# A change to a kernel

A Trainium2 kernel in raw Bass. Each change is traced through the code before it is run; then its result is given, and at the end why.

## The inputs

From the reference program:

~~~python
D_MODEL = 2048
BATCH = 1
SEQ = 256
DEPTH = 2
N_MIXERS = 2
N_LAYERS_A = (DEPTH + 1) // 2
N_LAYERS_B = DEPTH // 2
DSA_PATTERNS = ((128, 1), (512, 4), (2048, 16))
DSA_GROUPS = len(DSA_PATTERNS)
DSA_HEADS = 16
DSA_HEAD_DIM = 128
DSA_WIDTH = DSA_HEADS * DSA_HEAD_DIM
DSA_BLOCK = 128
DSA_IN = 3 * DSA_GROUPS * DSA_WIDTH + DSA_WIDTH
MLA_HEADS = 16
MLA_Q_RANK = 512
MLA_KV_RANK = 512
MLA_NOPE = 128
MLA_ROPE = 64
MLA_V = 128
MLA_WIDTH = MLA_HEADS * MLA_V
MLA_IN = MLA_Q_RANK + MLA_KV_RANK + MLA_ROPE + MLA_WIDTH
MLA_QBLOCK = 128
ROPE_THETA = 10000.0
RMS_EPS = 1e-6
LN_EPS = 1e-5
DEEPNORM_ALPHA = (2 * DEPTH) ** 0.25
DEEPNORM_BETA = (8 * DEPTH) ** -0.25
CHUNK = 64
EPS = 1e-6
NEG = -1e30
CONV_K = 4
HD_A = 128
W_A = D_MODEL // 2
H_A = W_A // HD_A
LOOKBACK = 8
BAND = (LOOKBACK + 1) * CHUNK
REL_MAX = 256
H_B = 4
W_B = D_MODEL // 2
HD_B = W_B // H_B
FORGET_BIAS = 3.0
W_C = D_MODEL // 2
N_BLK_C = 8
BLK_C = W_C // N_BLK_C
C_RG = 8.0
HD_D = 128
def setup_inputs(seed=0):
    out = dict(first_inputs(seed))
    for name, value in second_inputs(seed + 1).items():
        if name != "x":
            out[name + "_2"] = value
    return out
def setup_inputs(seed=0):
    import zlib
    import numpy as np
    out = dict(_drawn_inputs(seed))
    spreads = {}
    factors = {'mla_q_norm': 8.0,
     'mla_kv_norm': 8.0,
     'ev_qn_gain_2': 8.0,
     'ev_kn_gain_2': 8.0,
     'ev_rel_bias_2': 4.734,
     'od_conv_c_b_2': 4.293,
     'od_gate_b_2': 6.961,
     'od_onorm_2': 3.558}
    for name, (base, spread) in spreads.items():
        noise = np.random.default_rng([zlib.crc32(name.encode()), seed]).standard_normal(out[name].shape)
        drawn = base * np.exp(spread * noise) if base else spread * noise
        out[name] = jnp.asarray(drawn.astype(out[name].dtype))
    for name, factor in factors.items():
        out[name] = (out[name] * factor).astype(out[name].dtype)
    return out
~~~

## The kernel

This version passes the check below. Parts that the changes do not touch are left out, as marked.

~~~python
from contextlib import ExitStack
import math
import numpy as np
import concourse.bass as bass
import concourse.mybir as mybir
F32 = mybir.dt.float32
F32R = mybir.dt.float32r
I32 = mybir.dt.int32
ALU = mybir.AluOpType
ACT = mybir.ActivationFunctionType
AX = mybir.AxisListType
P = 128
D = 2048
S = 256
TB = S // P
KT = D // P
N = 512
# ... lines 18 to 26 left out
AHEAD = 3
# ... lines 28 to 34 left out
class Marks:
    def __init__(self, sem, names):
        self.sem, self.n, self.names = sem, 0, []
        for name in names.split():
            name, _, k = name.partition("*")
            self.names += [f"{name}{i}" for i in range(int(k))] if k else [name]
        self.place = {name: i for i, name in enumerate(self.names)}
        assert len(self.place) == len(self.names)
    def up(self, name):
        assert self.names[self.n % len(self.names)] == name, (name, self.names[self.n % len(self.names)])
        self.n += 1
        return self.sem, 1
    def at(self, turn, name):
        return self.sem, turn * len(self.names) + self.place[name] + 1
    def all(self, turns):
        return self.sem, turns * len(self.names)
def run(side):
    for _ in side:
        pass
def turns(n):
    for _ in range(n):
# ... lines 56 to 64 left out
    to = steps()
    return lambda step: to(step * (4, 6)[lane] // 3)
def beside(side, at, more):
    n = 0
    while n < at:
        next(side, None)
# ... lines 71 to 74 left out
def lanes(gates, delta, lru, gated):
# ... lines 76 to 79 left out
    while any(lane):
        for side in lane:
            if side and tick >= side[0][0] and next(side[0][1], "over") == "over":
# ... lines 83 to 86 left out
    for side in sides:
# ... lines 88 to 91 left out
def both(a, b):
    more = True
    while more:
        more = next(a, "over") != "over"
        if next(b, "over") != "over":
# ... lines 97 to 99 left out
def paced(side, n):
    for _ in side:
        for _ in range(n):
            yield
def bc(ap, dim, n):
    u = ap.unsqueeze(dim)
    shape = list(u.shape)
# ... lines 107 to 112 left out
def build_program(nc, a, out, layers=(0, 1, 2, 3)):
    assert tuple(layers) == (0, 1, 2, 3)
    ctx = ExitStack()
    with ctx:
# ... lines 117 to 120 left out
        def sem(name):
            return ctx.enter_context(nc.semaphore(name))
        raw = sb("raw", [P, 4, 4, N])
        whi = sb("whi", [P, 4, 2, N], F32R)
        wlo = sb("wlo", [P, 4, 2, N], F32R)
        xx = sb("xx", [P, 2, KT, S], F32R)
        xh, xl = xx[:, 0], xx[:, 1]
# ... lines 128 to 142 left out
        ps = ctx.enter_context(nc.psum_tensor("ps", [P, 8, N], F32))
        class Carve:
            def __init__(self, at=0):
                self.at = at
            def __call__(self, *shape):
                n = int(np.prod(shape))
                ap = work[:, self.at:self.at + n]
                self.at += n
                assert self.at <= WORK, self.at
                if len(shape) > 1:
                    names = "abcd"[:len(shape)]
                    ap = ap.rearrange(f"p ({' '.join(names)}) -> p {' '.join(names)}", **dict(zip(names, shape)))
                return ap
        raw_in = [sem(f"raw_in{j}") for j in range(4)]
        hi_done, lo_done, half_done = sem("hi_done"), sem("lo_done"), sem("half_done")
        x_in = [sem(f"x_in{q}") for q in range(4)]
        rows_in = [sem(f"rows_in{q}") for q in range(4)]
        first_in = [sem(f"first_in{h}") for h in range(4)]
        x_out = [sem(f"x_out{q}") for q in range(5)]
        vec_in, tab_in = sem("vec_in"), [sem("pos_in"), sem("inv_in")]
        ln_in, l2_in, l3_in = [sem("lng_in"), sem("lnb_in")], [sem("relb_in"), sem("ifb_in")], \
            [sem("gw_in"), sem("alog_in"), sem("dtb_in"), sem("onorm_in")]
        const = marks("const", "zero ident ones nhalf")
        setup_d = marks("setup_d", "zero vec")
        setup_p = marks("setup_p", "vec")
        rope_d = marks("rope_d", "pos ang*2 k0 k1 r*3 lim rc gt sub end")
        rope_a, rope_p = marks("rope_a", "raw tab"), marks("rope_p", "tab")
        m0_g = marks("m0_g", "iota zero first0 first1 band0 band1 same1 same2")
        m0_d = marks("m0_d", "bits0 low0 high0 bits1 low1 high1")
        xt_p, xt_a, xt_d = marks("xt_p", "t"), marks("xt_a", "hi"), marks("xt_d", "lo")
        yt_p, yt_a, yt_d = marks("yt_p", "t"), marks("yt_a", "hi"), marks("yt_d", "lo")
# ... lines 174 to 190 left out
        ct_p, ct_a, ct_d = marks("ct_p", "t"), marks("ct_a", "hi"), marks("ct_d", "lo")
# ... lines 192 to 206 left out
        c3_d = marks("c3_d", "neg min relu sp sp1 sp2 sp4 gb xor b0 l0 b1 l1 b2 l2 b3 l3 b4 l4 b5 l5 b6 l6 diag")
        c3_a = marks("c3_a", "exp ln")
        dg_a = marks("dg_a", "rows read tanh al exp ln")
        dg_d = marks("dg_d", "rows beta dt neg min relu sp gg rg dec*2 dcol")
# ... lines 211 to 307 left out
        class L3:
# ... lines 309 to 314 left out
            sp, sp1, sp2, tmp8, hgb = c(8), c(8), c(8), c(8), c(16)
# ... lines 316 to 342 left out
        places, at = {}, 0
        for name, _, n in rows:
# ... lines 345 to 366 left out
        def by_block(w, c0, j):
            return N, [(lambda r, s=s: block_half(r[:, 2 * s:2 * s + 2]),
                        w[(8 * j + 4 * s) * P:(8 * j + 4 * s + 4) * P, c0:c0 + HALF].rearrange("(t p) n -> p t n", p=P))
                       for s in range(2)]
        def block_half(v):
            return flat(v).rearrange("p (t n) -> p t n", n=HALF)
# ... lines 373 to 383 left out
        def few_high(h, n):
            return flat(whi[:, h % 4])[:, 0:16 * low_at(n)].rearrange("p (t n) -> p t n", t=8)[:, :, 0:n]
        def few_low(h, n):
            return flat(whi[:, h % 4])[:, 0:16 * low_at(n)].rearrange("p (t n) -> p t n", t=8)[:, :, low_at(n):low_at(n) + n]
        def few_both(h, n):
            return flat(whi[:, h % 4])[:, 0:16 * low_at(n)].rearrange("p (t n) -> p t n", t=8)[:, :, 0:low_at(n) + n]
# ... lines 390 to 413 left out
        def weights():
            for pair in range(8):
                cols = [pair * HALF + (3 * g + t) * D for g, t in L0.BLOCKS]
                for c in cols[0:6]:
                    yield from (by_block(L0.w, c, j) for j in range(2))
                for n in (6, 8):
                    yield from (by_columns(L0.w, cols[n:n + 2], j) for j in range(4))
            yield from last_weights(L0.w_out, 0)
            yield from (by_rows(L1.w, 0, N, j) for j in range(4))
            yield all_rows(L1.w, 1024, 64)
            for c0 in (512, *(1088 + N * s for s in range(4))):
                yield from (by_rows(L1.w, c0, N, j) for j in range(4))
            for quad in range(4):
                for p in range(2):
                    yield by_heads(L1.wq, 2 * quad + p, L1.QH)
                    yield by_heads(L1.wkv, 2 * quad + p, L1.KH)
            yield from last_weights(L1.w_out, 1)
            for pair in range(4):
                for t in (0, 2):
                    cols = [pair * HALF + t * L2.W, pair * HALF + (t + 1) * L2.W]
                    yield from (by_columns(L2.w, cols, j) for j in range(4))
                    if pair + t == 0:
                        yield all_rows(L2.w, 9 * L2.W, 8)
            for s in range(2):
                yield from (by_rows(L2.w, 8 * L2.W + s * N, N, j) for j in range(4))
            for head in range(4):
                for t in (4, 6):
                    cols = [head * HALF + t * L2.W, head * HALF + (t + 1) * L2.W]
                    yield from (by_columns(L2.w, cols, j) for j in range(4))
            yield from last_weights(L2.w_out, 2)
            yield all_rows(L3.w, 6 * L3.W, 16)
            for c0 in (0, N):
                yield from (by_rows(L3.w, c0, N, j) for j in range(4))
            for half in range(2):
                for pair in (2 * half, 2 * half + 1):
                    cols = [pair * HALF + 2 * L3.W, pair * HALF + 3 * L3.W]
                    yield from (by_columns(L3.w, cols, j) for j in range(4))
                    if pair == 2 * half:
                        yield from (by_rows(L3.w, 4 * L3.W + half * N, N, j) for j in range(4))
            for c0 in (L3.W, L3.W + N, 5 * L3.W, 5 * L3.W + N):
                yield from (by_rows(L3.w, c0, N, j) for j in range(4))
            yield from last_weights(L3.w_out, 3)
        nothing = iter(())
        widths = [n for n, _ in weights()]
        loaded = [0] * 4
# ... lines 459 to 471 stand in the diff
                if u >= 4:
                    sp.wait_ge(lo_done, 2 * (u - 4) + 2)
                for dst, src in halves:
                    sp.dma_start(dst(raw[:, u % 4]), src).then_inc(raw_in[u % 4], 16)
                if u == 3:
                    sp.dma_start(small[:, 8:8 + TB].bitcast(I32), a["positions"][0].rearrange("(p t) -> p t", t=TB),
                                 allow_slow_non_contiguous=True).then_inc(tab_in[0], 16)
                    sp.dma_start(L0.inv, row(a["inv_freq"], 96)).then_inc(tab_in[1], 16)
                if u == 8:
                    sp.wait_ge(*setup_d.at(0, "zero"))
                    for name, src, n in rows:
                        g, o = places[name] // P, places[name] % P
                        sp.dma_start(vrows[o:o + n, g, :], src).then_inc(vec_in, 16)
                if u in ROWS_AT:
                    q = ROWS_AT.index(u)
                    sp.wait_ge(*xt_p.at(7, "t"))
                    sp.dma_start(x[:, :, q * N:(q + 1) * N],
                                 a["x"][0].rearrange("(t p) d -> p t d", p=P)[:, :, q * N:(q + 1) * N]).then_inc(rows_in[q], 16)
            out_rows = out[0].rearrange("(t p) d -> p t d", p=P)
            for q in range(3):
                sp.wait_ge(*add_d.at(3, f"add{q}"))
                sp.dma_start(out_rows[:, :, q * N:(q + 1) * N], x[:, :, q * N:(q + 1) * N]).then_inc(x_out[q], 16)
            for tb in range(TB):
                sp.wait_ge(*add_d.at(3, f"add{3 + tb}"))
                sp.dma_start(out_rows[:, tb, 3 * N:D], x[:, tb, 3 * N:D]).then_inc(x_out[3 + tb], 16)
            for n in range(5):
                sp.wait_ge(x_out[n], 16)
        def tensor(pe):
            half = [0]
            def unit(side, k0, n, bank, start, stop, fine=False, then=None):
                for s in range(2):
                    h = half[0]
                    pe.wait_ge(lo_done, h + 1)
                    for l in range(2):
                        k = k0 + 2 * s + l
                        hi, lo = whi[:, h % 4, l, 0:n], wlo[:, h % 4, l, 0:n]
                        for tb in range(TB):
                            o = ps[:, bank + tb, 0:n]
                            pe.matmul(o, xh[:, k, tokens[tb]], hi, start=start and s + l == 0, stop=False)
                            pe.matmul(o, xh[:, k, tokens[tb]], lo, start=False, stop=False)
                            m = pe.matmul(o, xl[:, k, tokens[tb]], hi, start=False, stop=stop and s + l == 2)
                            if l == 1 and tb == TB - 1:
                                m.then_inc(half_done, 1)
                            elif fine or tb == TB - 1:
                                next(side, None)
                    half[0] += 1
                    if fine:
                        next(side, None)
                    if s == 1 and then is not None:
# ... lines 521 to 534 stand in the diff
                                cols = slice(c * P, (c + 1) * P)
                                if k:
                                    pe.matmul(ps[:, bank + c, 0:S], lo[:, t, cols], xh[:, k, :], start=False, stop=False)
# ... lines 538 to 545 stand in the diff
                        half[0] += 1
                        next(side, None)
            def few_columns(side, n, bank, layer=None, between=None):
                for s in range(2):
                    h = half[0]
                    pe.wait_ge(lo_done, h + 1)
                    both_, hi = few_both(h, n), few_high(h, n)
                    for t in range(8):
                        k = 8 * s + t
                        if layer is not None and k % 2 == 0:
                            pe.wait_ge(*xt_d.at(8 * layer + k // 2, "lo"))
                        if k:
                            pe.matmul(ps[0:n, bank, 0:S], hi[:, t], xl[:, k, :], start=False, stop=False)
                        m = pe.matmul(ps[0:low_at(n) + n, bank, 0:S], both_[:, t], xh[:, k, :], start=k == 0, stop=k == KT - 1)
                        if k == 0:
                            m = pe.matmul(ps[0:n, bank, 0:S], hi[:, t], xl[:, k, :], start=False, stop=False)
                        if t == 7:
                            m.then_inc(half_done, 1)
                        if t % 2:
                            next(side, None)
# ... lines 566 to 571 left out
            def four(bank, src):
                for i in range(4):
                    m = pe.transpose(ps[:, bank, i * P:(i + 1) * P], src(i // 2, i % 2), ident[:, :])
                return m
            def keep_warm(n, bank):
                for _ in range(n):
                    pe.matmul(ps[:, bank, 0:P], ident[:, :], ident[:, :], start=True, stop=True)
            def turn_x(layer, groups=range(8)):
                for g in groups:
                    if layer in (1, 2) or g % 2 == 0:
                        pe.wait_ge(*x_there(layer, g))
                    if g >= 4:
                        pe.wait_ge(*xt_d.at(8 * layer + g - 4, "lo"))
                    four(4 + g % 4, lambda l, tb: x[:, tb, (2 * g + l) * P:(2 * g + l + 1) * P]).then_inc(*xt_p.up("t"))
            def first_slab(layer):
                keep_warm(14, 7)
                turn_x(layer, (0,))
                keep_warm(6, 7)
                for g in range(8):
                    h = half[0]
                    pe.wait_ge(*xt_d.at(8 * layer + g, "lo"))
                    pe.wait_ge(lo_done, h + 1)
                    for l in range(2):
                        k = 2 * g + l
                        hi, lo = whi[:, h % 4, l], wlo[:, h % 4, l]
                        for tb in range(TB):
                            o = ps[:, tb, :]
                            pe.matmul(o, xh[:, k, tokens[tb]], hi, start=k == 0, stop=False)
                            pe.matmul(o, xh[:, k, tokens[tb]], lo, start=False, stop=False)
                            m = pe.matmul(o, xl[:, k, tokens[tb]], hi, start=False, stop=k == KT - 1)
                        if k == 0:
                            turn_x(layer, (1,))
                    m.then_inc(half_done, 1)
                    half[0] += 1
                    if g < 6:
                        turn_x(layer, (g + 2,))
            def turning_x(layer):
                def then(j):
                    return (lambda: turn_x(layer, (2 * j, 2 * j + 1))) if j < 3 else None
# ... lines 611 to 617 left out
            def turning_y(layer, ready):
                def then(j):
                    def turn():
                        for i in (2 * j, 2 * j + 1):
                            if i < EARLY[layer]:
                                if i >= 2:
                                    pe.wait_ge(*yt_d.at(8 * layer + i - 2, "lo"))
# ... lines 625 to 627 left out
            def last_unit(k0, bank):
                for tb in range(TB):
                    for s in range(2):
                        h = half[0] + s
                        pe.wait_ge(lo_done, h + 1)
                        for l in range(2):
                            k = k0 + 2 * s + l
                            hi, lo = whi[:, h % 4, l], wlo[:, h % 4, l]
                            o = ps[:, bank + tb, :]
                            pe.matmul(o, xh[:, k, tokens[tb]], hi, start=False, stop=False)
                            pe.matmul(o, xh[:, k, tokens[tb]], lo, start=False, stop=False)
                            m = pe.matmul(o, xl[:, k, tokens[tb]], hi, start=False, stop=s + l == 2)
                        if tb:
                            m.then_inc(half_done, 1)
# ... lines 642 to 644 left out
            def last_product(layer, side, free, rest, ended, fine=False):
# ... lines 646 to 652 left out
                pe.wait_ge(*yt_d.at(8 * layer + EARLY[layer] - 1, "lo"))
                for u, (s, m) in enumerate(LAST_UNITS):
                    if u < 3 or u == 6:
                        pe.wait_ge(*yt_d.at(8 * layer + 2 * m + 1, "lo"))
# ... lines 657 to 659 left out
                for s in range(2):
                    pe.wait_ge(*add_d.at(layer, f"add{s}"))
                    if s == 0:
                        project(nothing, N, out_bank(s), fine=fine)
                        continue
# ... lines 665 to 681 left out
            def tables():
# ... lines 683 to 687 left out
                pe.wait_ge(*rope_a.at(0, "raw"))
                for n, v in enumerate((L0.cosr, L0.sinr)):
# ... lines 690 to 695 left out
            def heads0(pair):
                yield
                for hh in range(2):
# ... lines 699 to 709 left out
                    def pv():
                        for tb in range(TB):
                            for b, (g, kb) in enumerate(((0, 0), (0, 1), (1, tb), (2, tb))):
# ... lines 713 to 715 left out
                    if hh == 0:
                        pe.wait_ge(*p0_d.at(pair, "r5"))
                    yield from attend(2 * pair + hh, scores, turned, pv, 3, hh == 1)
            def beside0(pair, tables_):
                return beside(paced(heads0(pair - 1), 3) if pair else tables_, 54, paced(rope0(pair), 3))
# ... lines 721 to 728 stand in the diff
                    if s >= 2:
                        pe.wait_ge(*s0_d.at(pair, f"sum{s - 2}"))
                    elif pair:
                        pe.wait_ge(*e0_a.at(pair - 1, f"out{6 + s}"))
                    if s < 6:
# ... lines 734 to 738 left out
            last_product(0, heads0(7), [yt_d.at(5, "lo"), e0_a.all(8)], [], [hd_d.at(15, "fin")])
            def norms():
                pe.wait_ge(*rope_a.at(0, "raw"))
                for n, v in enumerate((cosb, sinb)):
# ... lines 743 to 746 left out
            def unit_of_heads(side, kind):
                for s in range(2):
                    h = half[0]
                    pe.wait_ge(lo_done, h + 1)
                    for l in range(2):
                        k = 4 * kind + 2 * s + l
                        first, last = s + l == 0, s + l == 2
                        for g in range(2 if kind else 3):
                            o = ps[:, 2 * kind + g // 2, g % 2 * S:(g % 2 + 1) * S]
                            hi, lo = whi[:, h % 4, l, g * P:(g + 1) * P], wlo[:, h % 4, l, g * P:(g + 1) * P]
                            pe.matmul(o, hi, xh[:, k, :], start=first and g != 1, stop=False)
                            pe.matmul(o, lo, xh[:, k, :], start=False, stop=False)
                            m = pe.matmul(o, hi, xl[:, k, :], start=False, stop=last and g != 0)
                        if kind:
                            hi, lo = whi[:, h % 4, l, S:N], wlo[:, h % 4, l, S:N]
                            for tb in range(TB):
                                o = ps[:, 3, tb * S:(tb + 1) * S]
                                pe.matmul(o, xh[:, k, tokens[tb]], hi, start=first and tb == 0, stop=False)
                                pe.matmul(o, xh[:, k, tokens[tb]], lo, start=False, stop=False)
                                m = pe.matmul(o, xl[:, k, tokens[tb]], hi, start=False, stop=last and tb == 1)
                        if l == 1:
                            m.then_inc(half_done, 1)
                        else:
                            next(side, None)
                    half[0] += 1
                    next(side, None)
            def attention1(quad):
# ... lines 774 to 776 left out
                for hh in range(4):
                    def scores():
                        for tb, (o, n) in enumerate(((0, P), (P, S))):
# ... lines 780 to 801 left out
            def turning_c(s):
                def turn():
                    pe.wait_ge(*la_d.at(0, "norm"))
                    pe.wait_ge(*la_a.at(0, "rows"))
                    for g in range(2):
                        if s:
                            pe.wait_ge(*ct_d.at(g, "lo"))
                        four(4 + g, lambda l, tb: L1.cc[:, s, tb, (2 * g + l) * P:(2 * g + l + 1) * P]).then_inc(*ct_p.up("t"))
                return turn if s < 2 else None
            def early_y():
                yield from turns(3)
                for i in range(4):
                    if i:
                        pe.wait_ge(*yt_d.at(8 + i - 1, "lo"))
# ... lines 816 to 823 left out
            for quad in range(4):
                side = nothing
                if quad:
                    side = attention1(quad - 1)
                    next(side)
                    next(side)
                    if quad == 3:
                        side = both(side, early_y())
                for p in range(2):
                    for kind in range(2):
                        if p or quad:
                            pe.wait_ge(*e1_a.at(quad - 1 + p, f"out{2 * (1 - p) + kind}"))
                        else:
                            pe.wait_ge(*g1_a.at(2 + kind, "tanh"))
                            pe.wait_ge(*ct_d.at(1 + 2 * kind, "lo"))
# ... lines 839 to 842 left out
            def attention2(pair):
# ... lines 844 to 851 left out
                for hh in range(2):
                    def scores():
                        for tb, (o, n) in enumerate(((0, P), (P, S))):
# ... lines 855 to 869 left out
            def gate_vectors():
# ... lines 871 to 875 left out
                for name, src, o in (("rli", L2.li, 0), ("rlf", L2.lf, S)):
                    pe.transpose(ps[0:4, 7, o:o + P], src[:, 0], ident[:, :])
                    pe.transpose(ps[0:4, 7, o + P:o + S], src[:, 1], ident[:, :]).then_inc(*mg_p.up(name))
                yield from turns(5)
                pe.wait_ge(*mg_d.at(0, "e"))
                for name, src, o in (("acol", L2.ra, 0), ("ecol", L2.rb, 8)):
                    pe.transpose(ps[:, 7, o:o + 4], src[0:4, 0:P], ident[0:4, 0:4])
                    pe.transpose(ps[:, 7, o + 4:o + 8], src[0:4, P:S], ident[0:4, 0:4]).then_inc(*mg_p.up(name))
# ... lines 884 to 959 left out
            def delta(pair):
# ... lines 961 to 978 left out
                for n, m_ in enumerate((v.M, v.Mt)):
# ... lines 980 to 1067 left out
            pe.wait_ge(*xt_d.at(8 * 3 + 4, "lo"))
            few_columns(nothing, 16, Q, 3, between=lambda: turn_x(3, (6, 7)))
            side = lanes(delta_gates, delta, lru, lambda n: nothing)
            free = [add_d.at(2, "add2"), add_d.at(2, "add4"), x3_a.at(0, "x"), x3_a.at(1, "x"), qk3_a.at(0, "qk"), v3_a.at(0, "v"), qk3_a.at(1, "qk"),
                    qk3_a.at(2, "qk"), v3_a.at(1, "v"), qk3_a.at(3, "qk"), z3_d.at(0, "z"), z3_d.at(1, "z")]
            for n in range(12):
                pe.wait_ge(*free[n])
                project(side, N, 2 * (n % 2), fine=True,
                        then=turning_y(3, [[z3_d.at(2, "z")], [], [], [], [z3_d.at(2, "mul")], []]) if n == 11 else None)
# ... lines 1077 to 1085 stand in the diff
                else:
                    act.wait_ge(raw_in[u % 4], loaded[u + 4])
                if h >= 4:
                    act.wait_ge(half_done, h - 3)
                n = widths[u]
                act.copy(whi[:, h % 4, :, 0:n] if n > FEW else few_high(h, n),
                         whole_half(raw[:, u % 4, 2 * (h % 2):2 * (h % 2) + 2], n)).then_inc(hi_done, 1)
            def unit_of_heads(side, then):
                next(side, None)
                split(half[0] + AHEAD)
                half[0] += 1
                next(side, None)
                split(half[0] + AHEAD)
                next(side, None)
                half[0] += 1
                then()
                next(side, None)
            def unit(side, fine=False, then=None):
                for s in range(2):
                    for step in range(3 if fine else 1):
                        if step == (1 if fine else 0):
                            split(half[0] + AHEAD)
                        next(side, None)
                    half[0] += 1
                    if fine:
                        next(side, None)
                    if s == 1 and then is not None:
                        then()
                    if not fine:
                        next(side, None)
            def few_columns(side, between=None):
                for s in range(2):
                    split(half[0] + AHEAD)
                    for _ in range(4):
                        next(side, None)
# ... lines 1121 to 1126 left out
            def turn_x(layer, groups=range(8)):
                for g in groups:
                    act.wait_ge(*xt_p.at(8 * layer + g, "t"))
                    if layer < 2:
                        m = act.copy(xh[:, 2 * g:2 * g + 2, :], ps[:, 4 + g % 4, :].rearrange("p (l t) -> p l t", l=2))
                    else:
                        for l in range(2):
                            k = 2 * g + l
                            m = act.activation(xh[:, k, :], ps[:, 4 + g % 4, l * S:(l + 1) * S], ACT.Copy,
                                               scale=vcol(GAINS[layer], 1, k))
                    m.then_inc(*xt_a.up("hi"))
            def turning_x(layer):
                def then(j):
                    return (lambda: turn_x(layer, (2 * j, 2 * j + 1))) if j < 3 else None
                return then
            def turn_y(layer, i):
                place, bank = y_place(layer, i)
                act.wait_ge(*yt_p.at(8 * layer + i, "t"))
                act.copy(in_order(layer, xh, place), turned_back(layer, bank)).then_inc(*yt_a.up("hi"))
# ... lines 1146 to 1165 left out
            def first_slab(layer):
# ... lines 1167 to 1171 left out
                turn_x(layer, (0,))
# ... lines 1173 to 1176 left out
                turn_x(layer, (1,))
                normalise(3, 1).then_inc(*ln_a.up("q2"))
                for g in range(8):
                    split(half[0] + AHEAD)
                    half[0] += 1
                    if g < 6:
                        turn_x(layer, (g + 2,))
            def attend(h, parts, scale, pt, tbank, gap, last):
                mx, nb, den, rden = head_scales(h)
                act.wait_ge(*hd_d.at(h, "nb"))
                for tb, w in enumerate(parts):
# ... lines 1188 to 1197 left out
            def gate(turn, src, c, scratch, half_scale=None):
                if half_scale is None:
                    act.activation(y[:, :, c], src, ACT.Copy, scale=0.5).then_inc(*g1_a.up("half"))
                    if turn:
                        act.wait_ge(*g1_d.at(turn - 1, "gate"))
                    act.activation(scratch, src, ACT.Tanh, scale=0.5).then_inc(*g1_a.up("tanh"))
                else:
                    for tb in range(TB):
                        m = act.activation(y[:, tb, c], src[:, tb], ACT.Copy, scale=half_scale[:, tb:tb + 1])
                    m.then_inc(*g1_a.up("half"))
                    act.wait_ge(*g1_d.at(turn - 1, "gate"))
                    for tb in range(TB):
                        m = act.activation(scratch[:, tb], src[:, tb], ACT.Tanh, scale=half_scale[:, tb:tb + 1])
                    m.then_inc(*g1_a.up("tanh"))
            def scaled(dst, src):
                for tb in range(TB):
                    m = act.activation(dst(tb), src(tb), ACT.Copy, scale=rstd[:, tb:tb + 1])
# ... lines 1215 to 1224 left out
            def table_rows(tb):
# ... lines 1226 to 1235 left out
                if tb == 1:
                    m.then_inc(*rope_a.up("raw"))
# ... lines 1238 to 1249 left out
            def heads0(pair):
# ... lines 1251 to 1257 left out
                    act.wait_ge(*hd_d.at(2 * pair - 1, "fin"))
                act.activation(L0.zs, L0.h[:, 9], ACT.Tanh).then_inc(*p0_a.up("z"))
                yield
                for hh in range(2):
                    yield from attend(2 * pair + hh, [L0.sm[:, 0], L0.sm[:, 1]], P ** -0.5, flat(L0.pt),
# ... lines 1263 to 1274 stand in the diff
                    b = bank0(s)
                    if s < 6:
                        unit(side)
                        unit(side)
                        act.wait_ge(half_done, half[0])
# ... lines 1280 to 1282 left out
                        continue
                    project(side, then=turning_y(0) if pair + s == 14 else None)
                    act.wait_ge(half_done, half[0])
# ... lines 1286 to 1295 left out
            def norms():
                act.wait_ge(*la_p.at(0, "tab"))
                for e in range(2):
                    for dst, o in ((L1.cost, 0), (L1.sint, S)):
                        m = act.copy(dst[64 * e:64 * e + 64].rearrange("p (i b) -> p i b", b=TB),
# ... lines 1301 to 1319 left out
            act.wait_ge(half_done, half[0])
            act.copy(L1.cc[:, 0], ps[:, 0:2, :]).then_inc(*la_a.up("out0"))
            few_columns(nothing)
            act.wait_ge(half_done, half[0])
# ... lines 1324 to 1326 left out
            act.wait_ge(half_done, half[0])
            act.copy(L1.cc[:, 1], ps[:, 2:4, :]).then_inc(*la_a.up("out2"))
            side = norms()
            def turning_c(s):
                def turn():
                    for g in range(2):
                        act.wait_ge(*ct_p.at(2 * s + g, "t"))
                        for l in range(2):
                            m = act.activation(xh[:, 4 * s + 2 * g + l, :], ps[:, 4 + g, l * S:(l + 1) * S], ACT.Copy,
                                               scale=vcol(("mq", "mk")[s], 1, 2 * g + l))
                        m.then_inc(*ct_a.up("hi"))
# ... lines 1338 to 1343 left out
            for slab in range(4):
                project(side, then=turning_c if slab == 3 else None)
                act.wait_ge(half_done, half[0])
# ... lines 1347 to 1349 left out
            for quad in range(4):
                side = nothing
                if quad:
                    side = attention1(quad - 1)
                    next(side)
                    next(side)
                    if quad == 3:
                        side = both(side, early_y())
                for p in range(2):
                    for kind in range(2):
                        def evict():
                            act.wait_ge(half_done, half[0])
# ... lines 1362 to 1377 left out
            def attention2(pair):
# ... lines 1379 to 1385 left out
                for n, (dst, g) in enumerate(((L2.qt, L2.gq), (L2.kt, vcol("kn", 1)))):
                    act.wait_ge(*p2_p.at(pair, f"turn{n}"))
                    act.activation(dst, ps[:, Q + 2 + n, :].rearrange("p (h t) -> p h t", h=2), ACT.Copy, scale=g) \
# ... lines 1389 to 1406 left out
            def mlstm(head):
# ... lines 1408 to 1412 left out
                for n, dst in enumerate((L2.mqt, L2.mkt)):
# ... lines 1414 to 1426 left out
            act.wait_ge(half_done, half[0])
            act.copy(L2.grow[0:8], ps[0:8, Q, 0:S])
            act.copy(L2.growl[0:8], ps[32:40, Q, 0:S]).then_inc(*mg_a.up("rows"))
            for pair in range(4):
                side = attention2(pair - 1) if pair else later(2, gate_vectors())
                if pair:
                    project(side)
                    act.wait_ge(half_done, half[0])
# ... lines 1435 to 1440 left out
                act.wait_ge(half_done, half[0])
# ... lines 1442 to 1451 left out
            for s in range(2):
                project(side)
                act.wait_ge(half_done, half[0])
# ... lines 1455 to 1458 left out
            for head in range(4):
                side = mlstm(head - 1) if head else nothing
                project(side)
                act.wait_ge(half_done, half[0])
# ... lines 1463 to 1466 left out
                act.wait_ge(half_done, half[0])
# ... lines 1468 to 1475 left out
            def lru(pair):
# ... lines 1477 to 1502 left out
                for out_, func, w, done in ((v.A, ACT.Exp, L3.sp1, "A"), (v.A2, ACT.Exp, L3.sp2, "asq"), (v.L, ACT.Tanh, L3.sp, "th")):
# ... lines 1504 to 1518 left out
            def delta(pair):
# ... lines 1520 to 1528 left out
                def first_tap(n):
                    kind, dst = kinds[n]
# ... lines 1531 to 1533 left out
                    for hh in range(2):
                        m = act.activation(dst[:, hh], v.cpd[:, 2 * n + hh, L3.PAD - 3:L3.PAD - 3 + S], ACT.Copy,
# ... lines 1536 to 1552 left out
                for hh in range(2):
                    h = 2 * pair + hh
                    for n, b_ in enumerate((L3.dcol[:, 0, h:h + 1], v.sc[:, 20 + hh:21 + hh], L3.dcol[:, 1, h:h + 1])):
# ... lines 1556 to 1595 left out
            few_columns(nothing, lambda: turn_x(3, (6, 7)))
            act.wait_ge(half_done, half[0])
# ... lines 1598 to 1622 left out
            for n, (arrived, which) in enumerate(((arrived_x, 0), (arrived_x, 1), (arrived_qk, 0), (arrived_v, 0), (arrived_qk, 1),
                                                  (arrived_qk, 2), (arrived_v, 1), (arrived_qk, 3), (arrived_z, 0),
                                                  (arrived_z, 1), (arrived_z, 2), (arrived_z, 3))):
                project(side, fine=True, then=turning_y(3) if n == 11 else None)
                act.wait_ge(half_done, half[0])
                arrived(which, 2 * (n % 2))
# ... lines 1629 to 1637 stand in the diff
                dve.tensor_tensor(wlo[:, h % 4, :, 0:n] if n > FEW else few_low(h, n),
                                  whole_half(raw[:, h // 2 % 4, 2 * (h % 2):2 * (h % 2) + 2], n),
                                  hi.bitcast(F32), ALU.subtract).then_inc(lo_done, 1)
            def unit_of_heads(side):
                next(side, None)
                split(half[0] + AHEAD)
                half[0] += 1
                next(side, None)
                split(half[0] + AHEAD)
                next(side, None)
                half[0] += 1
                next(side, None)
            def unit(side, fine=False, then=None):
                for s in range(2):
                    for step in range(3 if fine else 1):
                        if step == (2 if fine else 0):
                            split(half[0] + AHEAD)
                        next(side, None)
                    half[0] += 1
                    if fine:
                        next(side, None)
                    if s == 1 and then is not None:
                        then()
                    if not fine:
                        next(side, None)
            def few_columns(side, between=None):
                for s in range(2):
                    split(half[0] + AHEAD)
                    for _ in range(4):
                        next(side, None)
# ... lines 1668 to 1673 left out
            def turn_x(layer, groups=range(8)):
                for g in groups:
                    dve.wait_ge(*xt_a.at(8 * layer + g, "hi"))
                    if layer < 2:
                        m = dve.tensor_tensor(xl[:, 2 * g:2 * g + 2, :], ps[:, 4 + g % 4, :].rearrange("p (l t) -> p l t", l=2),
                                              xh[:, 2 * g:2 * g + 2, :].bitcast(F32), ALU.subtract)
                    else:
                        for l in range(2):
                            k = 2 * g + l
                            m = dve.scalar_tensor_tensor(out=xl[:, k, :], in0=ps[:, 4 + g % 4, l * S:(l + 1) * S],
                                                         scalar=vcol(GAINS[layer], 1, k), in1=xh[:, k, :].bitcast(F32),
                                                         op0=ALU.mult, op1=ALU.subtract)
                    m.then_inc(*xt_d.up("lo"))
            def turning_x(layer):
                def then(j):
                    return (lambda: turn_x(layer, (2 * j, 2 * j + 1))) if j < 3 else None
                return then
            def turn_y(layer, i):
                place, bank = y_place(layer, i)
                dve.wait_ge(*yt_a.at(8 * layer + i, "hi"))
                dve.tensor_tensor(in_order(layer, xl, place), turned_back(layer, bank),
                                  in_order(layer, xh, place).bitcast(F32), ALU.subtract).then_inc(*yt_d.up("lo"))
# ... lines 1696 to 1703 left out
            def last_product(layer, side, alpha, fine=False):
# ... lines 1705 to 1711 left out
                def add(q):
                    b = out_bank(q)
                    c = slice(q * N, (q + 1) * N)
                    dve.wait_ge(half_done, half[0])
# ... lines 1716 to 1723 left out
                def last_add(tb):
# ... lines 1725 to 1729 left out
                    else:
                        dve.wait_ge(half_done, half[0])
# ... lines 1732 to 1749 left out
                split(half[0] + AHEAD)
# ... lines 1751 to 1753 left out
            def first_slab(layer):
# ... lines 1755 to 1790 left out
                turn_x(layer, (0,))
                scaled(1)
                gain_and_bias(2)
                split(half[0] + AHEAD - 1)
                turn_x(layer, (1,))
                for g in range(8):
                    split(half[0] + AHEAD)
# ... lines 1798 to 1800 left out
                    if g < 6:
                        turn_x(layer, (g + 2,))
            def attend(h, parts, scale, fin, gap, last):
# ... lines 1804 to 1807 left out
                for tb, (s_, m_, w_) in enumerate(parts):
# ... lines 1809 to 1830 left out
                dve.tensor_scalar(hrstd[:, :], rstd[:, :], 0.5, None, ALU.mult).then_inc(*rms_d.up("half"))
# ... lines 1832 to 1847 left out
            def reduced():
                for i, cc in enumerate((c1, c2, two_pi - c1 - c2)):
# ... lines 1850 to 1864 left out
            def masks(i, dil):
# ... lines 1866 to 1868 left out
                for tb, name in enumerate(("low", "high")):
# ... lines 1870 to 1914 left out
                            m = dve.scalar_tensor_tensor(out=y[:, tb, c:c + P], in0=ps[:, Q + 3, tokens[tb]],
                                                         scalar=rden[:, tb:tb + 1], in1=L0.zs[:, tb, hh * P:(hh + 1) * P],
                                                         op0=ALU.mult, op1=ALU.mult)
                        return m
                    parts = [(ps[:, Q + tb, :], L0.mask[:, tb], L0.sm[:, tb]) for tb in range(TB)]
                    yield from attend(2 * pair + hh, parts, P ** -0.5, fin, 3, hh == 1)
# ... lines 1921 to 1930 stand in the diff
                    if s < 6:
                        unit(side)
                        unit(side)
                        dve.wait_ge(*e0_a.at(pair, f"out{s}"))
                        dve.tensor_tensor(L0.h[:, s], L0.h[:, s], ps[:, bank0(s):bank0(s) + 2, S:N], ALU.add) \
                            .then_inc(*s0_d.up(f"sum{s}"))
# ... lines 1937 to 1996 left out
            def turning_c(s):
                def turn():
                    for g in range(2):
                        dve.wait_ge(*ct_a.at(2 * s + g, "hi"))
                        for l in range(2):
                            k = 4 * s + 2 * g + l
                            m = dve.scalar_tensor_tensor(out=xl[:, k, :], in0=ps[:, 4 + g, l * S:(l + 1) * S],
                                                         scalar=vcol(("mq", "mk")[s], 1, 2 * g + l), in1=xh[:, k, :].bitcast(F32),
                                                         op0=ALU.mult, op1=ALU.subtract)
                        m.then_inc(*ct_d.up("lo"))
# ... lines 2007 to 2017 left out
            for quad in range(4):
                side = nothing
                if quad:
                    side = attention1(quad - 1)
                    next(side)
                    next(side)
                    if quad == 3:
                        side = both(side, early_y())
                for _ in range(4):
# ... lines 2027 to 2204 left out
            def delta(pair):
# ... lines 2206 to 2209 left out
                KINDS = (("q", v.QT), ("k", v.KT), ("v", v.VT))
                def conv(n, j):
                    kind, dst = KINDS[n]
# ... lines 2213 to 2216 left out
                def silu(n):
                    kind, dst = KINDS[n]
# ... lines 2219 to 2299 left out
                dve.tensor_tensor(v.Z, v.Z, bc(sc[:, 28:32], 2, P), ALU.mult).then_inc(*dd.up("on"))
# ... lines 2301 to 2308 left out
            def delta_gates():
# ... lines 2310 to 2314 left out
                dve.tensor_scalar(L3.sp, lam, -1.0, 0.0, ALU.mult, ALU.max).then_inc(*c3_d.up("relu"))
# ... lines 2316 to 2329 left out
                dve.tensor_tensor(L3.gg, L3.gg, L3.gtmp, ALU.add).then_inc(*dg_d.up("sp"))
                dve.wait_ge(*dg_d.at(0, "sp"))
# ... lines 2332 to 2346 left out
                dve.tensor_tensor(L3.sp, L3.sp, L3.tmp8, ALU.add).then_inc(*c3_d.up("sp"))
                dve.wait_ge(*c3_d.at(0, "sp"))
                dve.tensor_scalar(L3.sp1, L3.sp, -4.0, None, ALU.mult).then_inc(*c3_d.up("sp1"))
                dve.tensor_scalar(L3.sp2, L3.sp, -8.0, None, ALU.mult).then_inc(*c3_d.up("sp2"))
                dve.wait_ge(*c3_d.at(0, "sp2"))
                dve.tensor_scalar(L3.sp, L3.sp, 4.0, None, ALU.mult).then_inc(*c3_d.up("sp4"))
# ... lines 2353 to 2389 left out
        def gpsimd(pool):
# ... lines 2391 to 2402 left out
            for tb in range(TB):
                m = L0.mask[:, tb, 0:S].rearrange("p (b k) -> p b k", b=TB)
                pool.affine_select(out=m, in_=m, compare_op=ALU.is_ge, fill=NEG, base=tb,
                                   pattern=[[-1, TB], [-2, P]], channel_multiplier=2).then_inc(*m0_g.up(f"first{tb}"))
            for tb in range(TB):
                m = L0.mask[:, tb, 0:S].rearrange("p (b k) -> p b k", b=TB)
                pool.wait_ge(*m0_g.at(0, f"first{tb}"))
# ... lines 2410 to 2516 left out
        def _(eng):
            tensor(eng)
        @block.scalar
        def _(eng):
            scalar(eng)
        @block.vector
        def _(eng):
            vector(eng)
        @block.gpsimd
        def _(eng):
            gpsimd(eng)
        @block.sync
        def _(eng):
# ... lines 2530 to 2548 left out
~~~

## The check

Each version is built for the chip and then run in the instruction-level simulator with its race detector on. The run must end, and the outputs must be finite and agree with the reference within bounds. A version can fail by a data race, a semaphore race, a deadlock, NaN or inf, wrong values, a read of memory that it has not written, or a refusal by the build. The simulator fills memory that was never written with NaN and refuses most reads of bytes that still belong to an earlier tile.

## Change 1, to the kernel above

~~~diff
--- before.py
+++ after.py
@@ -459,13 +459,10 @@
         for n_, (_, parts_) in enumerate(weights()):
             loaded.append(loaded[n_] + (16 * len(parts_) if n_ >= 2 else 0))
         def sync(sp):
-            first = [half_ for _, halves in list(weights())[0:2] for half_ in halves]
             for q in range(4):
                 for tb in range(TB):
                     sp.dma_start(x[:, tb, q * N:(q + 1) * N],
                                  a["x"][0].rearrange("(p t) d -> p t d", t=TB)[:, tb, q * N:(q + 1) * N]).then_inc(x_in[q], 16)
-                dst, src = first[q]
-                sp.dma_start(dst(raw[:, q // 2]), src).then_inc(first_in[q], 16)
             for u, (_, halves) in enumerate(weights()):
                 if u < 2:
                     continue
@@ -521,14 +518,34 @@
                         then()
                     if not fine:
                         next(side, None)
+            def first_half_unit(bank, hi, lo):
+                pe.wait_ge(hi_done, 1)
+                for t in range(4):
+                    if t % 2 == 0:
+                        pe.wait_ge(*xt_d.at(t // 2, "lo"))
+                    for c in range(2):
+                        pe.matmul(ps[:, bank + c, :], hi[:, t, c * P:(c + 1) * P], xx[:, :, t, :], start=t == 0, stop=False)
+                    if t == 1:
+                        turn_x(0, (2, 3))
+                pe.wait_ge(lo_done, 1)
+                for t in range(4):
+                    for c in range(2):
+                        m = pe.matmul(ps[:, bank + c, 0:S], lo[:, t, c * P:(c + 1) * P], xh[:, t, :], start=False, stop=False)
+                m.then_inc(half_done, 1)
             def block_by_rows(side, bank, wait_x):
                 for u in range(2):
                     for s in range(2):
                         h = half[0]
+                        hi, lo = block_half(whi[:, h % 4]), block_half(wlo[:, h % 4])
+                        if wait_x and h == 0:
+                            first_half_unit(bank, hi, lo)
+                            next(side, None)
+                            half[0] += 1
+                            next(side, None)
+                            continue
                         if wait_x:
                             pe.wait_ge(*xt_d.at(2 * h + 1, "lo"))
                         pe.wait_ge(lo_done, h + 1)
-                        hi, lo = block_half(whi[:, h % 4]), block_half(wlo[:, h % 4])
                         for t in range(4):
                             k = 8 * u + 4 * s + t
                             for c in range(2):
@@ -538,8 +555,8 @@
                                 m = pe.matmul(ps[:, bank + c, :], hi[:, t, cols], xx[:, :, k, :], start=k == 0, stop=k == KT - 1)
                                 if k == 0:
                                     m = pe.matmul(ps[:, bank + c, 0:S], lo[:, t, cols], xh[:, k, :], start=False, stop=False)
-                            if wait_x and t == 1 and h < 2:
-                                turn_x(0, (2 * h + 4, 2 * h + 5))
+                            if wait_x and t == 1 and h < 3:
+                                turn_x(0, (2 * h + 2, 2 * h + 3))
                             if t == 1:
                                 next(side, None)
                         m.then_inc(half_done, 1)
@@ -721,8 +738,7 @@
             pe.wait_ge(*const.at(0, "ident"))
             keep_warm(10, 3)
             turn_x(0, (0, 1))
-            keep_warm(4, 3)
-            turn_x(0, (2, 3))
+            keep_warm(3, 3)
             for pair in range(8):
                 side = beside0(pair, tables())
                 for s in range(8):
@@ -1077,9 +1093,11 @@
             last_product(3, side, [yt_d.at(29, "lo"), z3_d.at(3, "z")], [], [z3_d.at(3, "mul")], fine=True)
         def scalar(act):
             half = [0]
+            ahead = [1]
             def split(h):
-                if h >= 2 * len(widths):
+                if not ahead[0] <= h < 2 * len(widths):
                     return
+                ahead[0] = h + 1
                 u = h // 2
                 if h < 4:
                     act.wait_ge(first_in[h], 16)
@@ -1263,12 +1281,15 @@
                                       flat4[:, 0:TB * N], 3, hh == 1)
             def beside0(pair, tables_):
                 return beside(paced(heads0(pair - 1), 3) if pair else tables_, 54, paced(rope0(pair), 3))
+            first = [half_ for _, halves in list(weights())[0:2] for half_ in halves]
+            for h, (dst, src) in enumerate(first):
+                act.dma_start(dst(raw[:, h // 2]), src).then_inc(first_in[h], 16)
             act.wait_ge(*const.at(0, "ones"))
             act.activation(small[:, 10:11], ones[:, 0:1], ACT.Sin)
-            for h in range(AHEAD):
+            turn_x(0, (0, 1))
+            for h in range(1, 4):
+                split(h)
                 turn_x(0, (2 * h, 2 * h + 1))
-                split(h)
-            turn_x(0, (6, 7))
             for pair in range(8):
                 side = beside0(pair, tables())
                 for s in range(8):
@@ -1629,9 +1650,11 @@
             last_product(3, side, fine=True)
         def vector(dve):
             half = [0]
+            ahead = [0]
             def split(h):
-                if h >= 2 * len(widths):
+                if not ahead[0] <= h < 2 * len(widths):
                     return
+                ahead[0] = h + 1
                 dve.wait_ge(hi_done, h + 1)
                 n = widths[h // 2]
                 hi = whi[:, h % 4, :, 0:n] if n > FEW else few_high(h, n)
@@ -1921,10 +1944,13 @@
             def beside0(pair, tables_):
                 return beside(paced(heads0(pair - 1), 3) if pair else tables_, 54, paced(rope0(pair), 3))
             dve.memset(vrows, 0.0).then_inc(*setup_d.up("zero"))
-            for h in range(AHEAD):
+            dve.wait_ge(first_in[0], 16)
+            dve.tensor_copy(whi[:, 0], raw[:, 0, 0:2]).then_inc(hi_done, 1)
+            turn_x(0, (0, 1))
+            split(0)
+            for h in range(1, 4):
+                split(h)
                 turn_x(0, (2 * h, 2 * h + 1))
-                split(h)
-            turn_x(0, (6, 7))
             for pair in range(8):
                 side = beside0(pair, tables())
                 for s in range(8):
~~~

### Trace

**Step 1. The hunks in order.**
- `sync`: drops the four first weight DMAs (`raw[:, 0]`, `raw[:, 1]`, `first_in[0..3]`); the x loads stay.
- `tensor`: new `first_half_unit` waits on `hi_done` and `xt_d`, then `lo_done`; it reads `whi`/`wlo` slot 0 and writes PSUM `bank`, `bank+1`. `block_by_rows` routes h = 0 there.
- `turn_x` inside the block now covers groups `2h+2, 2h+3` for h < 3.
- The prologue drops `turn_x(0, (2, 3))` and one warm matmul.
- `scalar`: `ahead = [1]` filters `split`; the four weight DMAs are issued here; prologue order is groups 0,1, then split(h) and groups 2h,2h+1 for h = 1..3.
- `vector`: `ahead = [0]`; a new `tensor_copy` into `whi[:, 0]` with `hi_done`; the prologue is reordered.

**Step 2. The moved DMAs.** `act.dma_start(dst(raw[:, h // 2]), src).then_inc(first_in[h], 16)` runs for h = 0..3, destinations slots 0,0,1,1. The Trainium skill's DMA page allows plain copies from the ACT queue. Each half keeps its own semaphore, one DMA each, so a wait for 16 means the half has landed. The next writer of slot 0 is SP at u = 4, behind `sp.wait_ge(lo_done, 2 * (u - 4) + 2)`, which is 2. Lo of half 0 and of half 1 are then done, and both follow their hi copies. Closed.

**Step 3. The `ahead` filter.** On ACT the prologue calls split(1), split(2), split(3), leaving `ahead` = 4. The first `unit(side)` calls `split(half[0] + AHEAD)` = split(3), which returns at once; the next trip calls split(4), and from there numbers rise by one. On DVE the prologue does split(0) to split(3), so `ahead` is again 4 and split(3) is again skipped. Half 4 reuses slot 0 behind `act.wait_ge(half_done, h - 3)`, value 1, which `m.then_inc(half_done, 1)` in `first_half_unit` supplies. Counts of `hi_done`: one by DVE for half 0, then one each by ACT from half 1, so totals match h + 1.

**Step 4. Can the reordered prologue stall?**
- PE: transposes 0,1; `first_half_unit` waits hi_done 1, then xt_d of group 0. At t = 1 it transposes groups 2,3 (g < 4, so no xt_d wait), then at t = 2 waits xt_d of group 1, then lo_done 1.
- ACT: groups 0,1, then split(1), then groups 2,3, which PE has issued by then.
- DVE: copy, groups 0,1, split(0), split(1) waiting hi_done 2, groups 2,3.
- PE at h = 1 waits xt_d of group 3 and lo_done 2, and at t = 1 turns groups 4,5, whose waits on xt_d are for groups 0 and 1.
- ACT split(2), groups 4,5; DVE the same. PE at h = 2 waits group 5 and turns 6,7. ACT and DVE do split(3) and 6,7; PE at h = 3 waits group 7.
Every wait has an earlier supplier, so there is no cycle.

**Step 5. Arithmetic of the first half.** For t = 0..3 and c = 0,1, the hi matmul has `xx[:, :, t, :]` as moving operand: 2 by 256, 512 columns, one bank. `start=t == 0` clears that bank once for each c. The lo matmuls then add into columns 0:S, already written. The other halves continue with k = 4 upward and `start=k == 0` false. The same products are summed as before, in another order. `keep_warm` writes bank 3 and the transposes banks 4 to 7. The values are right if the operands are ready.

**Step 6. The new DVE copy.** `dve.tensor_copy(whi[:, 0], raw[:, 0, 0:2])` has shape [128, 2, 512] on both sides, fp32 to float32r in SBUF, after `first_in[0]`. Both operands are legal for VectorE. This write is a second source for `hi_done`, hitherto incremented by ACT alone in the printed code.

**Step 7. Who can meet `hi_done >= 1`?** Two waits use that value: `pe.wait_ge(hi_done, 1)` and DVE's `dve.wait_ge(hi_done, h + 1)` with h = 0. The intended increment is DVE's copy. ACT's first increment is in split(1), after `act.wait_ge(first_in[1], 16)`. Is that ordered after DVE's copy?

What ACT has waited for by then: the const mark; `xt_p` of groups 0 and 1; `first_in[1]`. `xt_p` 0 and 1 come from PE's `turn_x(0, (0, 1))`, whose waits are the identity and `x_there`; `if g >= 4` excludes any wait on `xt_d`. PE executes these before its own hi_done wait, so nothing from DVE enters. `first_in[1]` is a DMA completion, and it proves nothing of DVE's copy. `act.wait_ge(half_done, ...)` is only for h >= 4.

So ACT can execute `.then_inc(hi_done, 1)` for half 1 before DVE has run the copy. Then hi_done is 1 with `whi[:, 0]` unwritten.

**Step 8. Does something later hide it?** On PE, the wait on `xt_d` of group 0 follows before the first matmul. That mark comes from a DVE instruction issued after the copy, so the data may well be in place there. This does not change that the semaphore wait itself can be satisfied by either of two unordered engines. DVE's own split(0) has only this wait between the copy and the read of `whi[:, 0]`. Group turns stand between them in the queue, but the VectorE page warns that queue order is no substitute for a semaphore on a read after write.

Later values: hi_done 2 needs both increments, so it is sound. ACT split(2) follows `xt_p` of groups 2 and 3, which PE issues after its hi_done wait and its xt_d wait, so only half 1 is exposed.

**Step 9. Weighing.** The DMAs, the split counts, the PSUM groups and the dependency cycle all hold. The fault is `hi_done` with two unordered incrementers, DVE for half 0 and ACT for half 1, against waits for 1. The lack of order exists on every schedule, since no chain links the two increments. A data race on `whi[:, 0]` would only be its consequence, and the xt_d wait covers that on PE. Values would probably be right in an ordinary timing. The forecast is a semaphore race reported on `hi_done`.

Verdict before the run: it fails with a semaphore race (chance of passing: 10 in 100).

### Result

The version failed with a semaphore race.

~~~text
SemaphoreRace: Activation (I-13418) increments semaphore 104:hi_done from 1 to 2 and is not ordered after PE (I-76)'s wait for it >= 1, which can be met by DVE (I-17102) (incremented it to 1) and also by this update: on hardware the wait may pass after either.
~~~

## Trying a fix

Step 7 found this fault. I-13418 is ACT's `.then_inc(hi_done, 1)` in `split(1)`, I-17102 the `tensor_copy` on DVE, I-76 PE's `pe.wait_ge(hi_done, 1)`. ACT's first increment needs a wait that only DVE's increment can meet; `act.wait_ge(hi_done, 1)` before the loop supplies it for both waits for 1.

~~~diff
--- before.py
+++ after.py
@@ -1288,4 +1288,5 @@
             act.activation(small[:, 10:11], ones[:, 0:1], ACT.Sin)
             turn_x(0, (0, 1))
+            act.wait_ge(hi_done, 1)
             for h in range(1, 4):
                 split(h)
~~~

ACT has not yet incremented `hi_done` at the new wait, so DVE's copy alone can meet it. ACT's later increments then follow the increment that PE's and DVE's waits for 1 count, which makes them safe. No count changes. No cycle arises: the copy waits for `first_in[0]`, whose DMA ACT issued earlier. What remains is a second fault that the first hid, perhaps in a left-out line of the prologue; the traced slots and marks show none. Chance of passing: 88 in 100.

The patched version passed the check.

The run confirms that the semaphore race is gone and that no second fault shows in the check; the patched version was not run on a chip. The patch cures the fault and keeps every hunk of the change. It gives up one overlap: ACT can no longer split half 1 while DVE still copies half 0. A separate semaphore for DVE's copy would be another place to mend.

## Why change 1 failed

An increment that a wait for at least a count did not count, but that could also meet it, is safe only when it is ordered after that wait, or after the increments that the wait counted. The message shows the case where neither holds. The opposite order, in which ACT's increment alone lets PE past the wait, was not run.

Before the change, the printed lines had ACT alone increment `hi_done`, so one engine's order kept each count tied to its half.

Harm on a chip is unclear. PE also waits `xt_d` of group 0, whose increment sits on a DVE subtraction queued after the copy, and two subtractions stand before DVE's own read. The VectorE page measured one intervening DVE op to remove a stale read, which is not a guarantee.

The trace in hindsight. The forecast was right, and step 7 decided it: it listed ACT's waits before its first increment and found none that leads back to DVE's copy. Its claim that nothing from DVE enters rests on `x_there` and on the writer of `const`, both left out; the message settles it for the pair it names. Step 4 says that PE has issued groups 2,3 by the time ACT reaches them. Nothing orders that: PE turns them only after its wait for `hi_done` 1 and its wait for `xt_d` of group 0, and it is ACT's wait on `xt_p` that holds ACT back. The step's conclusion that no cycle arises does not depend on it. Step 5 does not say which banks the block itself uses, and `bank0` is left out too. Step 8 weighed the `xt_d` wait on PE and the group turns on DVE, and rightly kept the harm to data apart from the race of the semaphore. The patched version keeps the moved DMAs, the `ahead` filter and the new order, and its pass bears out the conclusions of steps 2 to 5 for this check.

To carry over. When a change moves one increment of a counting semaphore to another engine, check each wait against every increment that it does not count but that could also meet it: such an increment must be ordered after the wait, or after the increments that the wait counts. Otherwise give the moved increment its own semaphore.
